# A change to a kernel

A Trainium2 kernel in raw Bass. Each change is traced through the code before it is run; then its result is given, and at the end why.

## The inputs

From the reference program:

~~~python
D_MODEL = 1024
BATCH = 1
SEQ = 256
DEPTH = 2
DEC_BATCH = 1
DEC_SEQ = 64
PAST_LEN = 512
CHUNK = 64
EPS = 1e-6
NEG_INF = -1e30
POOL_WINDOWS = (2, 4, 8, 16)
POOL_GROUPS = 4
POOL_GROUP_DIM = D_MODEL // 8
POOL_WIDTH = POOL_GROUPS * POOL_GROUP_DIM
POOL_HIST = 16 - 1
SWA_HEADS = 8
SWA_KV_HEADS = 2
SWA_HEAD_DIM = 64
SWA_GROUP = SWA_HEADS // SWA_KV_HEADS
SWA_WIDTH = SWA_HEADS * SWA_HEAD_DIM
SWA_KV_WIDTH = SWA_KV_HEADS * SWA_HEAD_DIM
WINDOW = 128
WINDOW_CHUNKS = WINDOW // CHUNK
BAND = WINDOW + CHUNK
NUM_BUCKETS = 32
MAX_DISTANCE = 128
MLA_HEADS = 8
MLA_NOPE_DIM = 64
MLA_ROPE_DIM = 32
MLA_QK_DIM = MLA_NOPE_DIM + MLA_ROPE_DIM
MLA_V_DIM = 64
MLA_Q_LORA = 384
MLA_KV_LORA = 256
MLA_WIDTH = MLA_HEADS * MLA_V_DIM
ROPE_THETA = 10000.0
Q_BLOCK = 128
N_BRANCH = 3
D_FF = -(-8 * D_MODEL // (3 * 256)) * 256
OFF_SWA_Q = POOL_WIDTH
OFF_SWA_K = OFF_SWA_Q + SWA_WIDTH
OFF_SWA_V = OFF_SWA_K + SWA_KV_WIDTH
OFF_MLA_Q = OFF_SWA_V + SWA_KV_WIDTH
~~~

The reference program's inputs, by name, type and shape:

~~~text
x_prompt: float32 [1, 256, 1024]
x_sample: float32 [1, 64, 1024]
cache_mla_latent: float32 [2, 1, 512, 256]
cache_mla_krope: float32 [2, 1, 512, 32]
cache_swa_k: float32 [2, 1, 128, 2, 64]
cache_swa_v: float32 [2, 1, 128, 2, 64]
state_pool: float32 [2, 1, 15, 512]
rel_bias: float32 [32, 8]
norm_mix: float32 [2, 1024]
w_in: float32 [2, 1024, 5024]
pool_w: float32 [2, 4, 128, 128]
pool_scale: float32 [2, 512]
swa_q_norm: float32 [2, 64]
swa_k_norm: float32 [2, 64]
swa_sink: float32 [2, 8]
mla_q_norm: float32 [2, 384]
mla_w_qup: float32 [2, 384, 768]
mla_kv_norm: float32 [2, 256]
mla_w_kvup: float32 [2, 256, 1024]
mla_qk_q_norm: float32 [2, 96]
mla_qk_k_norm: float32 [2, 96]
w_branch_pool: float32 [2, 512, 1024]
w_branch_swa: float32 [2, 512, 1024]
w_branch_mla: float32 [2, 512, 1024]
w_out: float32 [2, 1024, 1024]
norm_ffn: float32 [2, 1024]
w_gate_up: float32 [2, 1024, 5632]
w_down: float32 [2, 2816, 1024]
~~~

## The kernel

This version passes the check below. Parts that the changes do not touch are left out, as marked.

~~~python
import math
from contextlib import ExitStack
import concourse.bass as bass
import numpy as np
from concourse import mybir
F32 = mybir.dt.float32
F32R = mybir.dt.float32r
ALU = mybir.AluOpType
ACT = mybir.ActivationFunctionType
AX = mybir.AxisListType
ds = bass.ds
DEPTH, D, SEQ, DEC, PAST = 2, 1024, 256, 64, 512
T = SEQ + DEC
KC = D // 128
# ... lines 15 to 26 left out
FULLW = HIST + SEQ + HIST + DEC
# ... lines 28 to 53 left out
N_KV, N_Q, N_SWK, NNORM = 0, 1, 2, 3
NSTAT = NNORM + 2
C_MIX, C_FFN, C_PS, C_SWQ, C_SWK, C_MQ, C_MKV, C_GQ, C_GK, C_SINK, NPAR = 0, 8, 16, 20, 21, 22, 25, 27, 28, 29, 33
S_COR, S_EPS, S_OWN, NCS = 384, 448, 450, 452
K_ONES, K_BLK, K_ID, K_TAB, K_COR, K_EPS, K_ROW, K_NEG, NCST = 0, 128, 256, 384, 704, 768, 770, 898, 962
TABLE = ((0, 0, 64, 32), (0, 32, 64, 32), (0, 96, 64, 32), (1, 32, 96, 32),
# ... lines 60 to 64 left out
def fresh(kb):
    return slice(0 if kb < KB - 1 else HALF, 128)
# ... lines 67 to 73 left out
class Signals:
    def __init__(self, sem):
# ... lines 76 to 79 left out
        self.cst_in = sem("cst_in")
        self.rb_in = sem("rb_in")
        self.x_ready = sem("x_ready")
        self.h_high = sem("h_high")
# ... lines 84 to 89 stand in the diff
        self.cache_k = sem("cache_k")
        self.cache_v = sem("cache_v")
        self.cache_hist = sem("cache_hist")
# ... lines 93 to 100 left out
        self.stat_full = sem("stat_full")
# ... lines 102 to 124 left out
        self.q_sum = sem("q_sum")
        self.sq_swk = sem("sq_swk")
# ... lines 127 to 184 left out
def trunk(nc, w_all, x_in, par_in, cst_in, rb_in, oh_in, lat_in, kr_in, swk_in, swv_in, hist_in,
          y_out, lat_out, kr_out, k_out, v_out, pool_out, scratch):
    base = [(nc.sbuf_base + 63) // 64 * 64]
    def at(name, shape, dt, offset):
        return nc.alloc_sbuf_tensor_at(name, shape, dt, offset=offset)
    def size(shape):
        return int(np.prod(shape[1:])) * 4
    def sb(name, shape, dt=F32):
        t = at(name, shape, dt, base[0])
        base[0] += (size(shape) + 31) // 32 * 32
# ... lines 195 to 199 left out
    rW = base[0]
    WH = sb("WH", [128, RING, 1024], F32R)
    WF = at("WF", [128, KC, 64], F32, rW + U_KR % RING * 4096)
    WL = sb("WL", [128, RING, 1024], F32R)
# ... lines 204 to 210 stand in the diff
    par = sb("par", [128, (DEPTH + 1) * NPAR])
    small = sb("small", [128, 32])
    rq = sb("rq", [128, 20])
# ... lines 214 to 216 left out
    r0 = base[0]
    yPH = sb("yPH", [128, 4, T], F32R)
    yPL = sb("yPL", [128, 4, T], F32R)
# ... lines 220 to 225 stand in the diff
    rQ = base[0]
    Q = sb("Q", [ROWS, MH, T])
    rz = base[0]
# ... lines 229 to 231 left out
    base[0] = rz + 10240
# ... lines 233 to 235 left out
    kT = sb("kT", [128, 448])
# ... lines 237 to 248 left out
    r2 = base[0]
# ... lines 250 to 285 left out
    assert o <= nc.sbuf_usable_end and base[0] <= nc.sbuf_usable_end, (o, base[0], nc.sbuf_usable_end)
# ... lines 287 to 290 left out
    fp = at("fp", [128, 2, T], F32, r2 + 8 * T * 4)
    rb = at("rb", [32, 8], F32, rQ + 7 * T * 4)
    onehot = at("onehot", [32, 256], F32, rQ + 7 * T * 4 + 64)
# ... lines 294 to 300 stand in the diff
        return 4 + 2 * (kb % 2)
    def sbank(idx):
        return (2, 2, 2, 3, 0)[idx]
    def home(u):
        r = u % NU
# ... lines 306 to 313 stand in the diff
    eps = cst[:, S_EPS:S_EPS + 1]
    eps64 = cst[:, S_EPS + 1:S_EPS + 2]
    def used(l, u):
# ... lines 317 to 378 left out
    def _(sp):
        lat = lat_in[0:1].rearrange("a p c n -> (a p) c n")
        sp.dma_start(ckv[:, :, T:T + 128], lat[:, :, 0:128]).then_inc(s.cache_lat[0], 16)
        sp.dma_start(raw[:, 0, :], w_all[stored(0)]).then_inc(raw_ready[0], 16)
        sp.dma_start(raw[:, 1, :], w_all[stored(1)]).then_inc(raw_ready[1], 16)
        sp.dma_start(cst[:, K_ID:K_ID + 128], cst_in[:, K_ID:K_ID + 128]).then_inc(s.id_in, 16)
        sp.dma_start(krT[64:96, T:NKEY], kr_in[0:1].rearrange("a p n -> (a p) n")).then_inc(s.cache_kr, 16)
        sp.dma_start(ckv[:, :, T + 128:NKEY], lat[:, :, 128:PAST]).then_inc(s.cache_lat[1], 16)
        sp.dma_start(par[:, 0:DEPTH * NPAR], par_in).then_inc(s.par_in, 16)
        sp.dma_start(X[:, 0:2, :], x_in[:, 0:2, :]).then_inc(s.x_in[0], 16)
        sp.dma_start(raw[:, 2, :], w_all[stored(2)]).then_inc(raw_ready[2], 16)
        sp.dma_start(X[:, 2:4, :], x_in[:, 2:4, :]).then_inc(s.x_in[1], 16)
        sp.dma_start(X[:, 4:8, :], x_in[:, 4:8, :]).then_inc(s.x_in[2], 16)
# ... lines 392 to 398 stand in the diff
        for i in range(1, EARLY):
            for q in range(RING):
                sp.wait_ge(s.split_ready, i * RING + (q - RING + 1) + (i * RING + q in (U_QUP + 4, U_QUP + 5)))
                sp.dma_start(raw[:, q, :], w_all[stored(i * RING + q)]).then_inc(raw_ready[q], 16)
# ... lines 403 to 405 left out
                if 4 <= n < 12:
                    table, row, at_row, rows = TABLE[n - 4]
                    sp.dma_start((cos, sin)[table][row:row + rows, :],
                                 cst_in[at_row:at_row + rows, K_TAB:K_TAB + T]).then_inc(s.tab_in, 16)
                if n < 8:
                    if n == 0:
                        sp.wait_ge(s.brel_copied, 1)
                    sp.dma_start(scratch.rearrange("h (q r) -> h q r", r=257)[n:n + 1, :, 0:255],
# ... lines 414 to 416 left out
                if n == 0:
                    sp.wait_ge(s.brel_out, 128)
                kv, t = divmod(n, 4)
                src = scratch[n, 63:63 + 64 * 256].rearrange("(q r) -> q r", q=64)[:, 0:BAND]
                sp.dma_start(bias[t % 2 * 64:t % 2 * 64 + 64, 2 * kv + t // 2, :], src).then_inc(s.bias_in, 16)
        for l in range(DEPTH):
            if l > 0:
                for u in range(l * NU, l * NU + EARLY * RING):
                    sp.wait_ge(s.split_ready, u - RING + 1 + (u % NU in (U_QUP + 4, U_QUP + 5)))
                    sp.dma_start(raw[:, u % RING, :], w_all[stored(u)]).then_inc(raw_ready[u % RING], 16)
            with sp.Fori(l * NU // RING + EARLY, (l + 1) * NU // RING) as i:
                for q in range(RING):
                    sp.wait_ge(s.split_ready, i * RING + (q - RING + 1))
                    sp.dma_start(raw[:, q, :], w_all[ds(i * RING + q, 1)].rearrange("a p n -> (a p) n")) \
                        .then_inc(raw_ready[q], 16)
        for q in range(LEAD):
            sp.wait_ge(s.split_ready, DEPTH * NU - RING + q + 1)
            sp.dma_start(raw[:, q, :], w_all[DEPTH * NU + q]).then_inc(raw_ready[q], 16)
        for k in range(KC):
            sp.wait_ge(s.x_ready, 16 * DEPTH + k + 1)
            sp.dma_start(y_out[:, k:k + 1, :], X[:, k:k + 1, :]).then_inc(s.y_done, 16)
        sp.wait_ge(s.y_done, 16 * KC)
        sp.wait_ge(s.out_lat, 16 * DEPTH)
        sp.wait_ge(s.out_rest, 5 * 16 * DEPTH)
        sp.wait_ge(s.out_k, 2 * 16 * DEPTH)
    @block.tensor
    def _(pe):
        mm = nc.tensor.matmul
        def products(out, slot, c0, cols, high, low, first, last):
            mm(out, WH[:, slot, c0:c0 + cols], high, start=first, stop=False)
            mm(out, WH[:, slot, c0:c0 + cols], low, start=False, stop=False)
            return mm(out, WL[:, slot, c0:c0 + cols], high, start=False, stop=last)
# ... lines 449 to 466 left out
        def latent_sum(l):
            b = stat_bank(l, N_KV + 1)
            pe.wait_ge(s.kv_sum, l + 1)
            mm(psum[:, b, 0:T], ones, SQ[:, 0, :], start=True, stop=True).then_inc(s.stat_full, 1)
        def two_dense(l, u, banks, ah, al, ready, value, done, between=None, cuts=(0, KC - 1, KC),
                      behind_keys=False):
            for k0, k1 in zip(cuts, cuts[1:]):
                if k1 == KC and between is not None:
                    between()
                for q in range(2):
# ... lines 477 to 480 left out
                    for k in range(k0, k1):
                        if q == 0:
                            pe.wait_ge(ready, value + k + 1)
                        last = products(psum[:, banks[q], 0:T], (u + q) % RING, k * 128, 128, ah[:, k, :], al[:, k, :],
                                        k == 0, k == KC - 1)
                    if k1 == KC:
                        last.then_inc(done, 1)
        def stat_bank(l, idx):
# ... lines 489 to 507 stand in the diff
                pe.wait_ge(s.cache_kr, 16 * l + 16)
            else:
                pe.wait_ge(s.kr_ready, l + 1)
# ... lines 511 to 514 left out
        def rope_columns(l):
            open_tile(l, T_KR)
            pe.wait_ge(s.split_ready, l * NU + U_KR + 1)
            for k in range(KC):
                half = slice(k % 2 * 64, k % 2 * 64 + 64)
                last = mm(psum[half, tbank(T_KR), 0:T], WF[:, k, :], X[:, k, :], start=k < 2, stop=k >= KC - 2)
            last.then_inc(s.tile_full, 1)
        def key_rows(l, kb):
# ... lines 523 to 535 left out
            keys = slice(KEY0[kb], KEY0[kb] + 128)
            wh, wl = (w[:, U_KVK, :].rearrange("k (p c n) -> k c p n", p=4, c=2) for w in (WKH, WKL))
            for c in range(2):
                mm(out, ckvH[:, c, keys], wh[:, c], start=c == 0, stop=False)
                mm(out, ckvL[:, c, keys], wh[:, c], start=False, stop=False)
            if kb == 0:
                pe.wait_ge(s.split_ready, l * NU + U_KVK + 1)
            for c in range(2):
                last = mm(out, ckvH[:, c, keys], wl[:, c], start=False, stop=c == 1)
            last.then_inc(s.kn_full, 1)
        def value_rows(l, kb):
# ... lines 547 to 556 left out
            keys = slice(KEY0[kb], KEY0[kb] + 128)
            for c in range(2):
                mm(out, ckvH[:, c, keys], WKH[:, U_KVV, c * 512:c * 512 + 512], start=c == 0, stop=False)
                mm(out, ckvL[:, c, keys], WKH[:, U_KVV, c * 512:c * 512 + 512], start=False, stop=False)
            if kb == 0:
                pe.wait_ge(s.split_ready, l * NU + U_KVV + 1)
            for c in range(2):
                last = mm(out, ckvH[:, c, keys], WKL[:, U_KVV, c * 512:c * 512 + 512], start=False, stop=c == 1)
            last.then_inc(s.v_full, 1)
        def turn_keys(l, kb):
            pe.wait_ge(s.kn_rope, l * KB + kb + 1)
            pe.wait_ge(s.kn_ready, l * KB + kb + 1)
            for h in range(MH):
# ... lines 570 to 574 left out
                rows = fresh(kb)
# ... lines 576 to 579 left out
        def scores(l, i, part=0):
            if i == 0:
# ... lines 582 to 584 left out
                pe.wait_ge(s.stat_applied, l * NNORM + N_SWK + 1)
# ... lines 586 to 589 left out
            if i < 5:
                k0, nk, _, _, _ = SWA[i]
                for tp in range(2):
                    for h in range(2):
                        for kv in range(2):
                            rows, half = slice(kv * 64, kv * 64 + 64), slice(h * 64, h * 64 + 64)
# ... lines 596 to 623 left out
        def turn(l, i):
# ... lines 625 to 628 left out
            if i < 5:
# ... lines 630 to 633 left out
                if second is not None:
                    flat = Ps[:].rearrange("p t k -> p (t k)")
# ... lines 636 to 644 left out
        def values(l, i):
# ... lines 646 to 653 left out
            if i < 5:
# ... lines 655 to 660 left out
                else:
                    pe.wait_ge(s.pt_copied_act, 7 * l + i - 1)
                    for tp in range(2):
                        rows = slice(tp * 64, tp * 64 + 64)
# ... lines 665 to 672 left out
            else:
# ... lines 674 to 676 left out
                rows = [slice(0, 64), slice(64, 128)]
# ... lines 678 to 685 left out
                for kk in range(5):
                    for hq in range(2):
                        c = 768 + kk * 128 + hq * 64
                        p = PTm[:, c:c + 64] if kk < 4 else pt[:, 0, rows[hq]]
                        last = mm(psum[rows[hq], b, SEQ:T], V[:, (3, 4, 5, 6, 2)[kk], cols[hq]], p,
# ... lines 691 to 715 left out
        for _ in range(WARM):
            mm(psum[:, tbank(3), 0:T], ssum[:, 0:128], ssum[:], start=True, stop=True)
        for l in range(DEPTH):
# ... lines 719 to 725 left out
            if l == 0:
                pe.wait_ge(s.rb_in, 32)
                mm(psum[0:8, 3, 256:512], rb[:], onehot[:], start=True, stop=True).then_inc(s.brel_mm, 1)
# ... lines 729 to 745 left out
                    turn_keys(l, kb - 1)
            for q in range(10):
                dense(l, U_POOL + q, T_POOL + q)
# ... lines 749 to 758 stand in the diff
                t = T_TV + half
                open_tile(l, t)
                for e, c0 in enumerate((VBLK[0:3], VBLK[3:5])[half]):
                    last = nc.tensor.transpose(psum[:, tbank(t), e * 128:e * 128 + 128], vT[:, c0:c0 + 128], ident)
                last.then_inc(s.tile_full, 1)
            pe.wait_ge(s.std_ready, l * NSTAT + NSTAT - 1)
            for tp in range(2):
                pe.wait_ge(s.sq_swq, 4 * l + 2 * tp + 2)
                for i in range(SW_ITEMS):
                    c = 32 + 4 * i + tp
                    for h in range(2):
                        half = slice(h * 64, h * 64 + 64)
                        last = mm(psum[half, 3, c:c + 3:2], sqw[:, tp, i, half], blk[:, 0:65:64], start=True, stop=True)
# ... lines 772 to 791 left out
            for g in range(2):
                gate(l, g)
                for h in range(4 * g, 4 * g + 4, 2):
                    pe.wait_ge(s.sq_mq, 8 * l + h + 2)
                    for b in range(5):
                        c = 5 * (h // 2) + b
                        for hq in range(2):
                            last = mm(psum[hq * 64:hq * 64 + 64, 3, c:c + 1], sqm[:, (h + hq) % 4, b * 64:b * 64 + 64],
# ... lines 800 to 857 left out
    def _(act):
        A = nc.scalar.activation
# ... lines 860 to 885 left out
        def norm_chunk(l, which, k, high=True, square=True):
            if high:
                act.wait_ge(s.x_ready, 16 * l + 8 * which + k + 1)
                A(AH[:, k, :], X[:, k, :], ACT.Copy, scale=col((C_MIX, C_FFN)[which] + k, l)).then_inc(s.h_high, 1)
            if square:
                if k >= 4:
                    act.wait_ge(s.sq_used, 16 * l + 8 * which + k - 3)
                A(SQ[:, k % 4, :], X[:, k, :], ACT.Square).then_inc(s.sq_ready, 1)
# ... lines 894 to 899 left out
        def root(l, n, rows, width, count, e=eps):
            idx = n + 1
            act.wait_ge(s.stat_full, l * NSTAT + idx + 1)
# ... lines 903 to 906 left out
            A(stdk[0:rows, n % 2, 0:width], psum[0:rows, sbank(idx), 0:width], ACT.Sqrt, scale=1.0 / count,
              bias=e[0:rows]).then_inc(s.std_ready, 1)
        def rope_rows(l, part):
# ... lines 910 to 913 left out
            A(krs[:, b0:b1, :], src, ACT.Square).then_inc(s.kr_square, 1)
        def key_square(l, kb):
# ... lines 916 to 918 left out
            A(sqn[:, kb % 2, :], psum[:, kbank(kb), :], ACT.Square).then_inc(s.k_square, 1)
        def value_copy(l, kb):
            rows = fresh(kb)
            act.wait_ge(s.v_full, l * KB + kb + 1)
            nc.scalar.copy(V[rows, VSLOT[kb], :], psum[rows, kbank(kb) + 1, :]).then_inc(s.v_ready, 1)
        def key_root(l, kb):
# ... lines 925 to 927 left out
            A(rk[:, kb, :], ssq[:, kb, :], ACT.Sqrt, scale=1.0 / QK, bias=krm[:, 1, kb:kb + 1]).then_inc(s.k_std, 1)
        def key_columns(l, kb):
            r0 = fresh(kb).start
# ... lines 931 to 942 left out
        def root_stream(l, which):
            idx = 0 if which == 0 else NSTAT - 1
            act.wait_ge(s.stat_full, l * NSTAT + idx + 1)
            A(stdk[:, 0, 0:T], psum[:, sbank(idx), 0:T], ACT.Sqrt, scale=1.0 / D, bias=eps).then_inc(s.std_ready, 1)
        def gate_tanh(l, g):
            act.wait_ge(s.tile_free, l * NT + gate_tile(g) + 1)
            A(G[:, g, :], G[:, g, :], ACT.Tanh, scale=0.5).then_inc(s.gate_ready, 1)
# ... lines 950 to 986 left out
        def ffn_pair(l, j, p, first=False):
            for q in (2 * p, 2 * p + 1):
# ... lines 989 to 996 left out
                if q == 2 * p:
# ... lines 998 to 1000 left out
                    A(fth[:, p, :], fa[:, p, :], ACT.Tanh, scale=0.5).then_inc(s.th_ready, 1)
        act.wait_ge(s.warm_zero, 1)
        A(small[:, 31:32], ssum[:, 0:1], ACT.Sqrt)
# ... lines 1004 to 1009 left out
        for l in range(DEPTH):
# ... lines 1011 to 1046 left out
                    norm_chunk(l, 0, k, high=False)
                    if k == 3:
                        key_columns(l, CACHED - 1)
            else:
# ... lines 1051 to 1057 stand in the diff
            lay = lambda a: a[ds(l, 1)]
            if l > 0:
                act.wait_ge(s.out_k, 2 * 16 * l)
            act.dma_start(kT[:, 256:384], lay(swk_in).rearrange("a p n -> (a p) n")).then_inc(s.cache_k, 16)
            act.wait_ge(s.tile_free, l * NT + T_KV + 2)
            A(SQ[:, 0:2, :], kvr[:], ACT.Square).then_inc(s.sq_kv, 1)
            root(l, N_KV, 128, T, 256)
            high(l, U_POOL)
            act.wait_ge(s.stat_applied, l * NNORM + N_KV + 1)
# ... lines 1067 to 1074 left out
            for kb in range(CACHED, KB):
# ... lines 1076 to 1080 left out
                else:
                    act.wait_ge(s.tile_free, l * NT + T_QL + 3)
                    A(SQ[:, 0:3, :], qlr[:], ACT.Square).then_inc(s.sq_q, 1)
            act.dma_start(full[:, :, HIST + SEQ:2 * HIST + SEQ],
# ... lines 1085 to 1089 left out
            for q in range(10):
# ... lines 1091 to 1093 left out
                if q == 5:
                    act.wait_ge(s.tile_free, l * NT + T_POOL + 4)
                    for e, c0 in ((0, SEQ), (1, HIST + SEQ + DEC)):
                        act.dma_start(pool_out[ds(l * 2 + e, 1)].rearrange("a p g n -> (a p) g n"),
# ... lines 1098 to 1104 stand in the diff
                    act.wait_ge(s.cache_v, 16 * l + 16)
                    for e, c0 in ((0, 128), (1, 320)):
                        act.dma_start(v_out[ds(l * 2 + e, 1)].rearrange("a p n -> (a p) n"),
                                      vT[:, c0:c0 + WINDOW]).then_inc(s.out_rest, 16)
                if q == 0:
                    root(l, N_Q, 128, T, 384)
                if q == 1:
                    act.wait_ge(s.stat_applied, l * NNORM + N_Q + 1)
# ... lines 1113 to 1119 left out
            A(rw[:], psum[:, 3, 32:52], ACT.Sqrt, scale=1.0, bias=eps64).then_inc(s.swq_root, 1)
            for g in range(4):
                act.wait_ge(s.tile_full, l * NT + T_PY + g + 1)
                A(yPH[:, g, :], psum[:, tbank(T_PY + g), 0:T], ACT.Copy, scale=col(C_PS + g, l)).then_inc(s.yp_high, 1)
# ... lines 1124 to 1137 left out
            for g in range(2):
# ... lines 1139 to 1141 left out
                if g == 0:
                    act.wait_ge(s.stat_applied, l * NNORM + N_SWK + 1)
# ... lines 1144 to 1146 left out
                for h in range(4 * g, 4 * g + 4):
# ... lines 1148 to 1150 left out
                    A(sqm[:, h % 4, :], Q[:, h, :], ACT.Square).then_inc(s.sq_mq, 1)
                if g == 0:
                    high(l, U_GATE + g + LEAD)
            act.wait_ge(s.stat_applied, l * NNORM + N_SWK + 1)
            act.wait_ge(s.cache_k, 16 * l + 16)
            for e, c0 in ((0, 128), (1, 320)):
                act.dma_start(k_out[ds(l * 2 + e, 1)].rearrange("a p n -> (a p) n"),
                              kT[:, c0:c0 + WINDOW]).then_inc(s.out_k, 16)
            act.wait_ge(s.mq_stat, 8 * l + 8)
            A(rq[:], psum[:, 3, 0:20], ACT.Sqrt, scale=1.0 / QK, bias=eps).then_inc(s.mq_root, 1)
# ... lines 1161 to 1185 left out
            for r in range(4):
# ... lines 1187 to 1189 left out
                for q in range(2):
                    act.wait_ge(s.tile_free, l * NT + t0 + q + 1)
                    A(gm[:, q, :], gm[:, q, :], ACT.Tanh, scale=0.5).then_inc(s.gate_ready, 1)
                high(l, u0 + 2 + LEAD)
                for q in range(2):
                    m = 2 * r + q
                    act.wait_ge(s.msum_ready, 8 * l + m + 1)
                    A(BH[:, m, :], msum[:, q, :], ACT.Copy, scale=0.5).then_inc(s.m_high, 1)
# ... lines 1198 to 1222 left out
    def _(dve):
        v = nc.vector
        TT, STT = v.tensor_tensor, v.scalar_tensor_tensor
        step = [0]
        def link(l, ins):
            ins.then_inc(s.dve_step, 1)
            step[0] += 1
            dve.wait_ge(s.dve_step, l * DVE_STEPS + step[0])
        def low(l, u):
# ... lines 1232 to 1238 left out
            TT(wl, raw[:, u % RING, :], wh.bitcast(F32), ALU.subtract).then_inc(s.split_ready, 1)
        def cached_low(l, part):
            keys = (slice(T, T + 128), slice(T + 128, NKEY))[part]
            dve.wait_ge(s.ckv_cache_high, 2 * l + part + 1)
            TT(ckvL[:, :, keys], ckv[:, :, keys], ckvH[:, :, keys].bitcast(F32), ALU.subtract).then_inc(s.ckv_ready, 1)
# ... lines 1244 to 1246 left out
        def scaled(l, t, out):
            p = full_tile(l, t)
            TT(out, p[:, 0:T], rstd[:], ALU.mult).then_inc(s.tile_free, 1)
        def norm_low(l, which, k):
            dve.wait_ge(s.h_high, 16 * l + 8 * which + k + 1)
            STT(AL[:, k, :], X[:, k, :], col((C_MIX, C_FFN)[which] + k, l), AH[:, k, :].bitcast(F32),
                ALU.mult, ALU.subtract).then_inc(s.h_ready, 1)
        def stream_rstd(l, which):
            dve.wait_ge(s.std_ready, l * NSTAT + (1 if which == 0 else NSTAT))
            v.reciprocal(rstd[:], stdk[:, 0, 0:T]).then_inc(s.rstd_ready, 1)
            dve.wait_ge(s.rstd_ready, 2 * l + which + 1)
        def recip(l, n, rows, width):
            dve.wait_ge(s.std_ready, l * NSTAT + n + 2)
# ... lines 1260 to 1262 left out
        def rope_mean(l, part):
            b = (slice(0, CACHED), slice(CACHED, KB))[part]
            dve.wait_ge(s.kr_square, 2 * l + part + 1)
            v.tensor_reduce(krm[:, 0, b], krs[:, b, :], AX.X, ALU.add).then_inc(s.kr_sum, 1)
            dve.wait_ge(s.kr_sum, 2 * l + part + 1)
            v.tensor_scalar(krm[:, 1, b], krm[:, 0, b], 1.0 / QK, EPS, ALU.mult, ALU.add).then_inc(s.kr_mean, 1)
# ... lines 1269 to 1282 left out
        def key_columns(l, kb):
            r0 = fresh(kb).start
# ... lines 1285 to 1304 left out
        def gate_out(l, g):
            p = full_tile(l, gate_tile(g))
            TT(G[:, g, :], p[:, 0:T], rstd[:], ALU.mult).then_inc(s.tile_free, 1)
        def softmax_start(l, i):
            dve.wait_ge(s.s_full, l * ITEMS + i + 1)
            if i < 5:
# ... lines 1311 to 1320 left out
                TT(small[:, 8:12], sink, small[:, 24:28], ALU.subtract).then_inc(s.s_sub, 1)
# ... lines 1322 to 1329 left out
        def softmax_end(l, i):
            dve.wait_ge(s.p_ready, l * ITEMS + i + 1)
            if i < 5:
# ... lines 1333 to 1336 left out
                link(l, TT(small[:, 20:24], small[:, 16:20], small[:, 12:16], ALU.add))
                link(l, v.reciprocal(small[:, 20:24], small[:, 20:24]))
                TT(P, P, small[:, 20:24, None].to_broadcast([128, 4, nk]), ALU.mult).then_inc(s.p_norm, 1)
                return
            link(l, v.reciprocal(small[:, 16:21], small[:, 8:13]))
# ... lines 1342 to 1351 left out
        def branch_out(l, b, m):
# ... lines 1353 to 1355 left out
            STT(G_, G_, 1.0, p[:, 0:T], ALU.add, ALU.mult).then_inc(s.tile_free, 1)
        def query_rope(l, r):
# ... lines 1358 to 1360 left out
            for c in range(4):
                src, dst = (slice(32 * b, 32 * b + 32) for b in (c, c ^ 1))
                ins = TT(ssum[dst], p[src, 0:T], sin[src], ALU.mult)
            ins.then_inc(s.q_sine, 1)
            dve.wait_ge(s.q_sine, 2 * l + r + 1)
            link(l, TT(p[:, 0:T], p[:, 0:T], cos, ALU.mult))
            for c in range(2):
                half = slice(64 * c, 64 * c + 64)
                ins = TT(Q[NOPE:ROWS, 4 * r + 2 * c, :], p[half, 0:T], ssum[half], ALU.add)
                ins.then_inc(s.tile_free if c else s.q_turned, 1)
        def ffn_product(l, j, f_off):
# ... lines 1372 to 1374 left out
            STT(fp[:, p, :], fth[:, p, :], 1.0, fab[:, p, :], ALU.add, ALU.mult).then_inc(s.fp_ready, 1)
        def ffn_low(l, j, f_off):
            dve.wait_ge(s.fp_ready, l * FC + j * 2 + (f_off + 1))
            dve.wait_ge(s.act_high, l * FC + j * 2 + (f_off + 1))
            STT(actL[:, ds(j * 2 + f_off, 1), :].rearrange("p a n -> p (a n)"), fp[:, f_off % 2, :], 0.5,
                actH[:, ds(j * 2 + f_off, 1), :].rearrange("p a n -> p (a n)").bitcast(F32),
                ALU.mult, ALU.subtract).then_inc(s.act_ready, 1)
        def ffn_pair(l, j, p, first=False):
# ... lines 1383 to 1385 left out
            for q, out in ((2 * p, fa), (2 * p + 1, fb)):
                u = U_FFN + q + LEAD
                dve.wait_ge(s.high_ready, l * NU + j * 4 + (u + 1))
                TT(WL[:, u % RING, :], raw[:, u % RING, :], WH[:, u % RING, :].bitcast(F32), ALU.subtract) \
                    .then_inc(s.split_ready, 1)
                if first and q == 0:
                    stream_rstd(l, 1)
                dve.wait_ge(s.tile_full, l * NT + j * 4 + (T_FFN + q + 1))
                TT(out[:, p, :], psum[:, tbank(T_FFN + q), 0:T], rstd[:], ALU.mult).then_inc(s.tile_free, 1)
# ... lines 1395 to 1400 stand in the diff
        low(0, U_KVV)
        cached_low(0, 1)
        for l in range(DEPTH):
            step[0] = 0
            dve.wait_ge(s.par_in, 16)
            TT(kgain[0:QK], col(C_GK, l, slice(0, QK)), col(C_GQ, l, slice(0, QK)), ALU.mult)
            for kb in range(CACHED):
                key_scale(l, kb)
                if kb == 0:
                    dve.wait_ge(s.gains_in, 32)
                    TT(kgain[QK:ROWS], gains[QK:ROWS, l, 1:2], gains[QK:ROWS, l, 0:1], ALU.mult).then_inc(s.gains, 1)
# ... lines 1412 to 1430 left out
            TT(WF[:], raw[:, U_KR % RING, :].rearrange("p (k c) -> p k c", k=KC)[:, :, 0:64],
               col(C_MIX, l, n=KC)[:, :, None].to_broadcast([128, KC, 64]), ALU.mult).then_inc(s.split_ready, 1)
            low(l, U_QL)
            low(l, U_QL + 1)
            stream_rstd(l, 0)
# ... lines 1436 to 1442 stand in the diff
            dve.wait_ge(s.tile_free, l * NT + T_KR + 1)
            link(l, TT(krt[64:128, 0, :], krt[64:128, 0, :], rstd[64:128], ALU.mult))
            TT(krt[64:96, 1, :], krt[64:96, 0, :], cos[64:96], ALU.mult)
            link(l, TT(krt[64:96, 2, :], krt[96:128, 0, :], sin[96:128], ALU.mult))
            TT(krT[64:96, 0:T], krt[64:96, 1, :], krt[64:96, 2, :], ALU.add).then_inc(s.kr_ready, 1)
            r = recip(l, N_KV, 128, T)
# ... lines 1449 to 1451 left out
            for c in range(2):
                dve.wait_ge(s.ckv_high, 2 * l + c + 1)
                ins = TT(ckvL[:, c, 0:T], ckv[:, c, 0:T], ckvH[:, c, 0:T].bitcast(F32), ALU.subtract)
# ... lines 1455 to 1462 left out
            for q in range(10):
                if q < 4:
# ... lines 1465 to 1467 left out
                    TT(full[:, q, HIST:HIST + SEQ], p[:, 0:SEQ], rstd[:, 0:SEQ], ALU.mult)
                    TT(full[:, q, 2 * HIST + SEQ:FULLW], p[:, SEQ:T], rstd[:, SEQ:T], ALU.mult) \
                        .then_inc(s.tile_free, 1)
                elif q < 6:
                    out = kT if q == 4 else vT
                    p = full_tile(l, T_POOL + q)
                    TT(out[:, 0:SEQ], p[:, 0:SEQ], rstd[:, 0:SEQ], ALU.mult)
                    TT(out[:, 384:448], p[:, SEQ:T], rstd[:, SEQ:T], ALU.mult).then_inc(s.tile_free, 1)
                else:
                    scaled(l, T_POOL + q, qsr[:, q - 6, :])
                if q == 0:
                    key_columns(l, KB - 1)
                    r = recip(l, N_Q, 128, T)
# ... lines 1481 to 1486 left out
                if 3 <= q < 7:
# ... lines 1488 to 1491 left out
                    ws = (wsum, wsum2)[g % 2][:, g % 2, :]
                    for a, b, n in ((HIST, 0, SEQ), (2 * HIST + SEQ, SEQ, DEC)):
                        ins = STT(tR[:, g % 3, b:b + n], ws[:, a:a + n], 1.0 / POOLS[g], full[:, g, a:a + n],
# ... lines 1495 to 1500 stand in the diff
                    TT(cqL[:], qlr[:], cqH[:].bitcast(F32), ALU.subtract).then_inc(s.cq_ready, 3)
                if 5 <= q < 9:
                    g = q - 5
                    dve.wait_ge(s.d_high, 4 * l + g + 1)
                    TT(dL[:, g, :], tR[:, g % 3, :], dH[:, g, :].bitcast(F32), ALU.subtract).then_inc(s.d_low, 1)
                if q == 8:
                    recip(l, N_SWK, 128, T)
                if q == 9 and l == 0:
                    v.tensor_reduce(rq[:, 0:1], ident[:, 0:64], AX.X, ALU.add).then_inc(s.own_parts, 1)
                    for e in range(2):
                        v.tensor_reduce(rq[:, 1 + e:2 + e],
                                        ident[:, 64:128].rearrange("p (x y m) -> p x y m", x=2, y=2)[:, :, e, :],
                                        AX.XY, ALU.add).then_inc(s.own_parts, 1)
                    dve.wait_ge(s.own_parts, 3)
                    TT(own, rq[:, 1:3], rq[:, 0:1].to_broadcast([128, 2]), ALU.add).then_inc(s.own_ready, 1)
# ... lines 1516 to 1526 left out
            for g in range(4):
                dve.wait_ge(s.yp_high, 4 * l + g + 1)
                STT(yPL[:, g, :], psum[:, tbank(T_PY + g), 0:T], col(C_PS + g, l), yPH[:, g, :].bitcast(F32),
                    ALU.mult, ALU.subtract).then_inc(s.tile_free, 1)
            dve.wait_ge(s.swq_root, l + 1)
            link(l, v.reciprocal(rw[:], rw[:]))
# ... lines 1533 to 1535 left out
            STT(kT[:, 0:SEQ], kT[:, 0:SEQ], col(C_SWK, l), stdk[:, 0, 0:SEQ], ALU.mult, ALU.mult)
            STT(kT[:, 384:448], kT[:, 384:448], col(C_SWK, l), stdk[:, 0, SEQ:T], ALU.mult, ALU.mult) \
# ... lines 1538 to 1540 left out
            for h in range(2):
                for kv in range(2):
                    ins = v.tensor_copy(sink2[h * 64:h * 64 + 64, 2 * kv:2 * kv + 2],
                                        col(C_SINK + h, l, slice(kv * 64, kv * 64 + 64), 3)[:, 0:3:2])
# ... lines 1545 to 1549 left out
            link(l, v.reciprocal(rq[:], rq[:]))
            link(l, v.tensor_scalar(rq[:], rq[:], MSCALE, None, ALU.mult))
# ... lines 1552 to 1573 left out
            for r in range(4):
# ... lines 1575 to 1581 left out
                for q in range(2):
                    p = full_tile(l, t0 + 2 + q)
                    dve.wait_ge(s.gate_ready, 24 * l + 16 + 2 * r + q + 1)
                    STT(mt[:, q, :], gm[:, q, :], 1.0, p[:, 0:T], ALU.add, ALU.mult).then_inc(s.tile_free, 1)
            merged_low(l, 6)
            merged_low(l, 7)
            for m in range(KC):
# ... lines 1589 to 1592 left out
                TT(X[:, m, :], psum[:, m % 4, 0:T], X[:, m, :], ALU.add).then_inc(s.x_ready, 1)
# ... lines 1594 to 1602 left out
            for half in range(2):
# ... lines 1604 to 1609 left out
                for m in range(4):
                    k = 4 * half + m
                    dve.wait_ge(s.down_full, 8 * l + k + 1)
                    TT(X[:, k, :], psum[:, k, 0:T], X[:, k, :], ALU.add).then_inc(s.x_ready, 1)
            assert step[0] == DVE_STEPS, ("DVE_STEPS", step[0])
# ... lines 1615 to 1621 stand in the diff
            pool.wait_ge(s.pool_step, l * POOL_STEPS + step[0])
        def sum_squares(l, which, k0=1, k1=KC):
            c = 16 * l + 8 * which
            for k in range(k0, k1):
                pool.wait_ge(s.sq_ready, c + k + 1)
                if k == 1:
                    g_.tensor_tensor(ssum[:], SQ[:, 0, :], SQ[:, 1, :], ALU.add).then_inc(s.sq_used, 2)
                else:
                    pool.wait_ge(s.sq_used, c + k)
                    g_.tensor_tensor(ssum[:], ssum[:], SQ[:, k % 4, :], ALU.add).then_inc(s.sq_used, 1)
        def low(l, u):
            pool.wait_ge(s.high_ready, l * NU + u + 1)
            if U_QUP <= u < U_QUP + 3:
                for (out, src), (high, _) in zip(qup_pieces(u, raw, WL), qup_pieces(u, raw, WH)):
                    ins = g_.tensor_tensor(out, src, high.bitcast(F32), ALU.subtract)
                ins.then_inc(s.split_ready, 1)
                return
            g_.tensor_tensor(WL[:, u % RING, :], raw[:, u % RING, :], WH[:, u % RING, :].bitcast(F32), ALU.subtract) \
                .then_inc(s.split_ready, 1)
# ... lines 1641 to 1650 stand in the diff
            if kb >= 2:
                pool.wait_ge(s.kt_full, 2 * (l * KB + kb) - 2)
            pool.wait_ge(s.k_recip, l * KB + kb + 1)
            groups = Kn[:, kb % 2, :, :].rearrange("p (i e) (g d) -> p i (e g) d", e=2, d=ROPE // 2)
            scale = rk[:, kb, :].rearrange("p (i e) -> p i e", e=2)
            for a, at_heads in enumerate((slice(4, 16, 11), slice(6, 14, 7))):
                ins = g_.tensor_tensor(groups[:, :, at_heads, :],
# ... lines 1658 to 1660 left out
        for l in range(DEPTH):
            step[0] = 0
            if l > 0:
                pool.wait_ge(s.down_full, 8 * l)
            g_.memset(Kn[:, :, :, NOPE:ROWS], 0.0).then_inc(s.kn_zero, 1)
            pool.wait_ge(s.kn_zero, l + 1)
            for kb in range(CACHED):
                rope_keys(l, kb)
                if l == 0 and kb == 0:
                    pool.wait_ge(s.split_ready, U_KV)
                    low(l, U_KV)
                if l > 0 and kb < 2:
# ... lines 1673 to 1678 stand in the diff
            low(l, U_POOL + 1)
            for kb in range(CACHED, KB):
                rope_keys(l, kb)
# ... lines 1682 to 1685 left out
            g_.memset(full[:, :, 0:HIST], 0.0).then_inc(s.hist_zero, 1)
# ... lines 1687 to 1689 left out
            for g in range(4):
# ... lines 1691 to 1696 left out
                for e in range(g + 1):
# ... lines 1698 to 1700 left out
                    link(l, g_.tensor_tensor(out[:, lo:FULLW], src[:, lo:FULLW], src[:, lo - d:FULLW - d], ALU.add))
                    src = out
                g_.tensor_tensor(src[:, HIST:HIST + 16], src[:, HIST:HIST + 16], cor[:, g, :], ALU.mult) \
# ... lines 1704 to 1707 left out
            for j in range(4):
                for u in range(3):
                    low(l, gate_unit(BR_GATES + j) + u + LEAD)
                for m in (2 * j, 2 * j + 1):
                    pool.wait_ge(s.tile_free, l * NT + branch_tile(1, m) + 1)
                    g_.tensor_tensor(G[:, m, :], G[:, m, :], G[:, 8 + m, :], ALU.add).then_inc(s.gsum_ready, 1)
            for m in range(KC):
                pool.wait_ge(s.tile_free, l * NT + T_MERGE + 4 * (m // 2) + 2 + m % 2 + 1)
                pool.wait_ge(s.gsum_ready, 8 * l + m + 1)
                if m >= 2:
# ... lines 1718 to 1723 stand in the diff
                ab(l, j, 0)
                ab(l, j, 1)
            sum_squares(l + 1, 0, 1, 4)
            assert step[0] == POOL_STEPS, ("POOL_STEPS", step[0])
    ctx.close()
def kernel(x_prompt, x_sample, cache_mla_latent, cache_mla_krope, cache_swa_k, cache_swa_v,
# ... lines 1730 to 1791 left out
    cst = np.zeros((128, NCST), np.float32)
# ... lines 1793 to 1847 left out
~~~

## The check

Each version is built for the chip and then run in the instruction-level simulator with its race detector on. The run must end, and the outputs must be finite and agree with the reference within bounds. A version can fail by a data race, a semaphore race, a deadlock, NaN or inf, wrong values, a read of memory that it has not written, or a refusal by the build. The simulator fills memory that was never written with NaN and refuses most reads of bytes that still belong to an earlier tile.

## Change 1, to the kernel above

~~~diff
--- before.py
+++ after.py
@@ -84,6 +84,10 @@
         self.h_ready = sem("h_ready")
         self.sq_ready = sem("sq_ready")
         self.sq_used = sem("sq_used")
+        self.flat_made = sem("flat_made")
+        self.mix_split = sem("mix_split")
+        self.sum_high = sem("sum_high")
+        self.swk_low = sem("swk_low")
         self.rstd_ready = sem("rstd_ready")
         self.cache_lat = [sem(f"cache_lat{i}") for i in range(2)]
         self.cache_kr = sem("cache_kr")
@@ -204,7 +208,9 @@
     rstd = sb("rstd", [128, T])
     ssum = sb("ssum", [128, T])
     bias = sb("bias", [128, 4, BAND])
+    rC = base[0]
     cst = sb("cst", [128, NCS])
+    flat = at("flat", [128, 256], F32R, rC + K_ONES * 4)
     cos = sb("cos", [128, T])[:, :]
     sin = sb("sin", [128, T])[:, :]
     gains = sb("gains", [128, DEPTH, 2])
@@ -220,6 +226,8 @@
     SQ = at("SQ", [128, 4, T], F32, r0)
     sqw = at("sqw", [128, 2, 5, 128], F32, r0)
     krt = at("krt", [128, 3, T], F32, r0 + 4 * T * 4)
+    sumH = at("sumH", [128, T], F32R, r0 + 4 * T * 4)
+    sumL = at("sumL", [128, T], F32R, r0 + 5 * T * 4)
     r1 = base[0]
     Kt = sb("Kt", [ROWS, MH, NKEY])
     V = sb("V", [128, 7, 512])
@@ -294,7 +302,7 @@
     psum = nc.alloc_psum_tensor("psum", [128, 8, 512], F32)
     s = Signals(nc.alloc_semaphore)
     raw_ready = [nc.alloc_semaphore(f"raw_ready{i}") for i in range(RING)]
-    DVE_STEPS, POOL_STEPS = 43, 11
+    DVE_STEPS, POOL_STEPS = 43, 12
     def tbank(t):
         return 4 + t % 4
     def kbank(kb):
@@ -306,8 +314,8 @@
         return (WKH[:, r, :], WKL[:, r, :]) if r < U_KV else (WH[:, u % RING, :], WL[:, u % RING, :])
     def col(c, l, rows=slice(0, 128), n=1):
         return par[rows, ds(l * NPAR + c, n)]
-    ones = cst[:, K_ONES:K_ONES + 128]
-    blk = cst[:, K_BLK:K_BLK + 128]
+    onesR, blkR = flat[:, 0:128], flat[:, 128:256]
+    ones, blk = onesR.bitcast(F32), blkR.bitcast(F32)
     ident = cst[:, K_ID:K_ID + 128]
     own = cst[:, S_OWN:S_OWN + 2]
     cor = cst[:, S_COR:S_COR + 64].rearrange("p (g c) -> p g c", g=4)
@@ -392,7 +400,6 @@
         sp.dma_start(raw[:, 3, :], w_all[stored(3)]).then_inc(raw_ready[3], 16)
         sp.dma_start(rb[:], rb_in).then_inc(s.rb_in, 16)
         sp.dma_start(onehot[:], oh_in).then_inc(s.rb_in, 16)
-        sp.dma_start(cst[:, 0:K_ID], cst_in[:, 0:K_ID]).then_inc(s.cst_in, 16)
         sp.dma_start(cst[:, S_COR:S_OWN], cst_in[:, K_COR:K_COR + 66]).then_inc(s.cst_in, 16)
         sp.dma_start(cos[64:96, :], cst_in[64:96, K_TAB:K_TAB + T]).then_inc(s.cst_in, 16)
         sp.dma_start(sin[96:128, :], cst_in[96:128, K_TAB:K_TAB + T]).then_inc(s.cst_in, 16)
@@ -489,19 +496,26 @@
             if idx >= 4:
                 pe.wait_ge(s.std_ready, l * NSTAT + idx - 3)
             return sbank(idx)
-        def stat_one(l, n, sem, value, mat, rows, sq, width):
+        def split_sum(b, mat):
+            mm(psum[:, b, 0:T], mat, sumH[:], start=True, stop=False)
+            mm(psum[:, b, 0:T], mat, sumL[:], start=False, stop=True).then_inc(s.stat_full, 1)
+        def stat_one(l, n, sem, value, mat):
             b = stat_bank(l, n + 1)
             pe.wait_ge(sem, value)
-            mm(psum[0:rows, b, 0:width], mat, sq, start=True, stop=True).then_inc(s.stat_full, 1)
+            split_sum(b, mat)
         def stat_mix(l, which):
             b = stat_bank(l, 0 if which == 0 else NSTAT - 1)
-            pe.wait_ge(s.cst_in, 64)
-            direct = 2 if l == which == 0 else 0
-            pe.wait_ge(s.sq_used, 16 * l + 8 * which + 8 - direct)
+            pe.wait_ge(s.flat_made, 5)
+            if l + which > 0:
+                pe.wait_ge(s.mix_split, l + which)
+                split_sum(b, onesR)
+                return
+            direct = 2
+            pe.wait_ge(s.sq_used, KC - direct)
             for n in range(direct):
                 pe.wait_ge(s.sq_ready, KC - direct + n + 1)
                 mm(psum[:, b, 0:T], ones, SQ[:, (KC - direct + n) % 4, :], start=n == 0, stop=False).then_inc(s.sq_used, 1)
-            mm(psum[:, b, 0:T], ones, ssum[:], start=direct == 0, stop=True).then_inc(s.stat_full, 1)
+            mm(psum[:, b, 0:T], ones, ssum[:], start=False, stop=True).then_inc(s.stat_full, 1)
         def turn_rope(l, part):
             if part == 0:
                 pe.wait_ge(s.id_in, 16)
@@ -749,10 +763,10 @@
                 if q == 6:
                     pe.wait_ge(s.kr_square, 2 * l + 2)
                     pe.wait_ge(s.brel_copied, 1)
-                    stat_one(l, N_SWK, s.sq_swk, l + 1, blk, 128, SQ[:, 3, :], T)
+                    stat_one(l, N_SWK, s.swk_low, l + 1, blkR)
                 if q == 0:
                     turn_keys(l, KB - 1)
-                    stat_one(l, N_Q, s.q_sum, l + 1, ones, 128, SQ[:, 0, :], T)
+                    stat_one(l, N_Q, s.q_sum, l + 1, onesR)
             pe.wait_ge(s.tile_free, l * NT + T_SV + 1)
             pe.wait_ge(s.cache_v, 16 * l + 16)
             for half in range(2):
@@ -1051,7 +1065,7 @@
                 key_columns(l, CACHED - 1)
             high(l, U_QL)
             high(l, U_QL + 1)
-            act.wait_ge(s.cst_in, 64)
+            act.wait_ge(s.cst_in, 48)
             root_stream(l, 0)
             rope_half(l)
             high(l, U_QL + 2)
@@ -1098,7 +1112,9 @@
                                       full[:, :, c0:c0 + HIST]).then_inc(s.out_rest, 16)
                     act.wait_ge(s.tile_free, l * NT + T_SK + 1)
                     A(SQ[:, 3, 0:SEQ], kT[:, 0:SEQ], ACT.Square)
-                    A(SQ[:, 3, SEQ:T], kT[:, 384:448], ACT.Square).then_inc(s.sq_swk, 1)
+                    A(SQ[:, 3, SEQ:T], kT[:, 384:448], ACT.Square)
+                    A(sumH[:, 0:SEQ], kT[:, 0:SEQ], ACT.Square)
+                    A(sumH[:, SEQ:T], kT[:, 384:448], ACT.Square).then_inc(s.sq_swk, 1)
                 if q == 6:
                     root(l, N_SWK, 128, T, 64)
                 if q == 7:
@@ -1395,6 +1411,11 @@
                 if q == 2 * p and before:
                     ffn_low(l, j, p - 1)
         v.memset(ssum[:], 0.0).then_inc(s.warm_zero, 1)
+        v.memset(onesR, 1.0).then_inc(s.flat_made, 1)
+        for h in range(2):
+            rows = slice(64 * h, 64 * h + 64)
+            v.memset(blkR[rows, 64 * h:64 * h + 64], 1.0).then_inc(s.flat_made, 1)
+            v.memset(blkR[rows, 64 - 64 * h:128 - 64 * h], 0.0).then_inc(s.flat_made, 1)
         v.memset(par[:, DEPTH * NPAR:(DEPTH + 1) * NPAR], 0.0).then_inc(s.x_ready, KC)
         cached_low(0, 0)
         low(0, U_KVK)
@@ -1436,7 +1457,7 @@
             scaled(l, T_KV, kvr[:, 0, :])
             scaled(l, T_KV + 1, kvr[:, 1, :])
             low(l, U_QL + 2)
-            dve.wait_ge(s.cst_in, 64)
+            dve.wait_ge(s.cst_in, 48)
             p = full_tile(l, T_KR)
             dve.wait_ge(s.kr_half, l + 1)
             TT(krt[64:128, 0, :], p[64:128, 0:T], krt[64:128, 1, :], ALU.add).then_inc(s.tile_free, 1)
@@ -1495,6 +1516,8 @@
                                   ALU.mult, ALU.subtract)
                     ins.then_inc(s.d_ready, 1)
                 if q == 5:
+                    dve.wait_ge(s.sq_swk, l + 1)
+                    TT(sumL[:], SQ[:, 3, :], sumH[:].bitcast(F32), ALU.subtract).then_inc(s.swk_low, 1)
                     v.memset(V[0:HALF, VSLOT[KB - 1], :], 0.0).then_inc(s.pad_rows, 1)
                 if q == 1:
                     dve.wait_ge(s.cq_high, l + 1)
@@ -1615,7 +1638,7 @@
     @block.gpsimd
     def _(pool):
         g_ = nc.gpsimd
-        step = [0]
+        step, highs = [0], [0]
         def link(l, ins):
             ins.then_inc(s.pool_step, 1)
             step[0] += 1
@@ -1641,10 +1664,21 @@
         def ab(l, j, p):
             pool.wait_ge(s.tile_free, l * NT + j * 4 + (T_FFN + 2 * p + 2))
             g_.tensor_tensor(fab[:, p, :], fa[:, p, :], fb[:, p, :], ALU.mult).then_inc(s.ab_ready, 1)
+        def split(a):
+            g_.tensor_copy(sumH[:], a).then_inc(s.sum_high, 1)
+            highs[0] += 1
+            pool.wait_ge(s.sum_high, highs[0])
+            return g_.tensor_tensor(sumL[:], a, sumH[:].bitcast(F32), ALU.subtract)
+        def split_mix(l, which):
+            pool.wait_ge(s.sq_used, 16 * l + 8 * which + 8)
+            pool.wait_ge(s.stat_full, l * NSTAT + (NSTAT - 1 if which else 0))
+            split(ssum[:]).then_inc(s.mix_split, 1)
         def sum_query_squares(l):
             pool.wait_ge(s.sq_q, l + 1)
             link(l, g_.tensor_tensor(SQ[:, 0, :], SQ[:, 0, :], SQ[:, 1, :], ALU.add))
-            g_.tensor_tensor(SQ[:, 0, :], SQ[:, 0, :], SQ[:, 2, :], ALU.add).then_inc(s.q_sum, 1)
+            link(l, g_.tensor_tensor(SQ[:, 0, :], SQ[:, 0, :], SQ[:, 2, :], ALU.add))
+            pool.wait_ge(s.stat_full, l * NSTAT + N_KV + 2)
+            split(SQ[:, 0, :]).then_inc(s.q_sum, 1)
         def rope_keys(l, kb):
             if kb in (0, CACHED):
                 pool.wait_ge(s.kr_rows, 2 * l + (1 if kb == 0 else 2))
@@ -1673,6 +1707,8 @@
                     sum_squares(l, 0, 4 + 2 * kb, 6 + 2 * kb)
             if l == 0:
                 sum_squares(l, 0, 1, KC - 2)
+            else:
+                split_mix(l, 0)
             pool.wait_ge(s.sq_kv, l + 1)
             g_.tensor_tensor(SQ[:, 0, :], SQ[:, 0, :], SQ[:, 1, :], ALU.add).then_inc(s.kv_sum, 1)
             pool.wait_ge(s.split_ready, l * NU + U_POOL + 1)
@@ -1718,6 +1754,7 @@
                     pool.wait_ge(s.m_ready, 8 * l + m - 1)
                 g_.tensor_tensor(msum[:, m % 2, :], mt[:, m % 2, :], G[:, m, :], ALU.add).then_inc(s.msum_ready, 1)
             sum_squares(l, 1)
+            split_mix(l, 1)
             ab(l, 0, 0)
             ab(l, 0, 1)
             with pool.Fori(1, FC // 2) as j:
~~~

### Trace

1. The hunks in order:
 - Signals: adds `flat_made`, `mix_split`, `sum_high`, `swk_low`.
 - SBUF: `flat` is laid over `cst` columns 0 to 255 as F32R. `sumH` and `sumL` are laid at r0+4T·4 and r0+5T·4.
 - `POOL_STEPS` goes 11 to 12. `ones` and `blk` become views of `flat`.
 - SP drops the DMA of `cst[:, 0:K_ID]`.
 - PE: `split_sum`, `stat_one` and `stat_mix` are reworked, and the N_SWK and N_Q calls now use F32R matrices.
 - ACT: `cst_in` wait 64 to 48, plus two squares into `sumH`.
 - DVE: five memsets, `cst_in` 48, and a subtraction into `sumL` at q == 5.
 - Pool: `split`, `split_mix`, a longer `sum_query_squares`, and calls of `split_mix(l, 0)` for l > 0 and `split_mix(l, 1)`.

2. Space: nothing calls `sb` anew. `flat` is 1024 bytes inside the 1808 of `cst`. `sumH` and `sumL` fall on planes 0 and 1 of `yPL`, hence on planes 0 and 1 of `krt`. Growth is zero.

3. Does the constants' replacement cover all bytes? `onesR` is columns 0:128. For h=0, rows 0:64 get 1.0 in 0:64 and 0.0 in 64:128. For h=1, rows 64:128 get 1.0 in 64:128 and 0.0 in 0:64. That is five increments, and PE executes `pe.wait_ge(s.flat_made, 5)` in the first `stat_mix`. Later readers such as `latent_sum` and the blk matmuls follow on PE. `ident` begins at column 256 and has its own `id_in`.

4. `cst_in`: three printed DMAs remain (cor/eps, cos, sin), so 48 is the full count. ACT and DVE both use 48. Other waits on it may stand in omitted lines; none is assumed.

5. `POOL_STEPS`: the pool windows link for g=0..3 with g+1 trips, 1+2+3+4 = 10. `sum_query_squares` now links twice. 10+2 = 12, matching the assertion. `highs` is never reset and `sum_high` never cleared, so that count holds across layers.

6. Operand legality: `split` uses GpSimd on SBUF only, writing F32R as `WL` already receives. Both matmul operands in `split_sum` are F32R, 320 columns, within one bank. The group uses start on the first and stop on the second.

7. Query sum: Pool waits `stat_full` ≥ l·NSTAT+2, so N_KV's matmul is over before `split(SQ[:, 0, :])`. Against `krt`: the fresh keys' rope chain needs `kr_ready`, raised by DVE after its last `krt` reads; the exact links are partly omitted. PE waits `q_sum`, raised by the final subtraction, which itself waited for `sum_high`. The count l+1 matches one increment per layer.

8. SWK sum: ACT writes `sumH` at q == 5. Could PE still read the query's `sumH`? ACT ran `root(l, N_Q, ...)` at q == 0, with `act.wait_ge(s.stat_full, l * NSTAT + idx + 1)`, so that read is done. DVE waits `sq_swk` l+1, whose ACT side needs `tile_free` of T_SK, raised by DVE at q == 4. No printed cycle. PE waits `swk_low` l+1 and reads both halves. `SQ[:, 3, :]` is released to ACT through `root(l, N_SWK, ...)` at q == 6.

9. `rope_half` writes `krt` plane 1, the bytes of `sumL`. ACT has `root_stream(l, 0)` in front, waiting `stat_full` ≥ l·NSTAT+1, so PE's reads in `stat_mix(l, 0)` have finished. Ordered after those reads.

10. Now the `mix_split` counts. With NSTAT = 5 and DEPTH = 2, Pool runs these splits, one increment each:
 - `split_mix(0, 1)` → 1
 - `split_mix(1, 0)` → 2
 - `split_mix(1, 1)` → 3

 Layer 0 with which=0 takes the direct path. PE waits `pe.wait_ge(s.mix_split, l + which)`:
 - (0,1): 1, correct
 - (1,0): 1, though its split raises the value to 2
 - (1,1): 2, though its split raises it to 3

11. Is (1,0) ordered by something else? The old `sq_used` wait now stands only after the early return, on the (0,0) path. `stat_bank` with idx 0 gives no wait, since it acts only for idx ≥ 4. `flat_made` ≥ 5 has long been met. The other Pool signals before the split, from `rope_keys(1, kb)` and `sum_squares`, come earlier in the Pool stream than the split. Signals after it, such as `kv_sum`, depend through `sq_kv` and the KV `tile_free` on `rstd`, hence on this very `stat_full`. So PE cannot have waited on one of them first. Nothing orders PE's read of `sumH` and `sumL` after Pool's writes of layer 1.

12. Does anything order Pool's write after PE's premature read? `split_mix(1, 0)` waits `stat_full` ≥ 5, the total after layer 0. The read raises it to 6, which is not awaited. The accesses are unordered both ways: `g_.tensor_copy(sumH[:], a)` against `mm(..., mat, sumH[:], ...)`.

13. (1,1): PE waits ≥ 2, already met by the (1,0) split. `stat_bank` idx 4 waits `std_ready` ≥ 5+1, which is old. The same missing order recurs. Pool there waits `stat_full` ≥ 9, so its write follows the SWK read, yet PE's read is not held for it.

14. Would it be caught otherwise? If PE runs early at (1,0) it reads finite leftovers in these bytes (the old FFN split), giving a wrong norm. No deadlock follows, since PE waits for too little. The values would suffer, but the missing order itself exists on every schedule and is met in layer 1's first norm.

15. Weighing: space, step counts, constants and the SWK and query splits close on printed lines. The threshold `l + which` is one short in both norms of layer 1, because each layer past the first adds two splits. The forecast is a data race on `sumH`/`sumL` between Pool and PE at `stat_mix(1, 0)`, with wrong values as the secondary effect.

Verdict before the run: it fails with a data race (chance of passing: 4 in 100).

### Result

The version was refused by the build.

~~~text
AssertionError: memset: ap has dtype dt.float32r, which MEMSET cannot write (the compiler back end fails NEFF generation with NCC_IXCG864, an ISA check); memset a float32 bitcast of the access pattern instead, ap.bitcast(dt.float32), which fills it with the constant's float32 bits (a float32r matmul truncates the low 12 mantissa bits of whatever the tile holds)
  line 1874, in kernel: trunk(nc, *args)
  line 1238, in trunk: @block.vector
  line 1414, in _: v.memset(onesR, 1.0).then_inc(s.flat_made, 1)
~~~

## Trying a fix

The message says that MEMSET cannot write `dt.float32r`; its line 1414 is `v.memset(onesR, 1.0)`. The change declares `flat` as F32R and cuts `onesR` and `blkR` from it, so that memset and both block memsets in the loop below it have an F32R destination. The build stops at the first. A repair can memset the same bytes through float32 views. `ones` and `blk` already are those views, so using them keeps the F32R matmul operands; 1.0 and 0.0 have no low mantissa bits to lose. The refusal hides the fault of steps 10 to 13. Splits raise `mix_split` to 1, 2 and 3 for (0,1), (1,0) and (1,1), while `l + which` asks for 1, 1 and 2. `2 * l + which` asks for the right counts, and the patch mends that too.

~~~diff
--- before.py
+++ after.py
@@ -508,5 +508,5 @@
             pe.wait_ge(s.flat_made, 5)
             if l + which > 0:
-                pe.wait_ge(s.mix_split, l + which)
+                pe.wait_ge(s.mix_split, 2 * l + which)
                 split_sum(b, onesR)
                 return
@@ -1412,9 +1412,9 @@
                     ffn_low(l, j, p - 1)
         v.memset(ssum[:], 0.0).then_inc(s.warm_zero, 1)
-        v.memset(onesR, 1.0).then_inc(s.flat_made, 1)
+        v.memset(ones, 1.0).then_inc(s.flat_made, 1)
         for h in range(2):
             rows = slice(64 * h, 64 * h + 64)
-            v.memset(blkR[rows, 64 * h:64 * h + 64], 1.0).then_inc(s.flat_made, 1)
-            v.memset(blkR[rows, 64 - 64 * h:128 - 64 * h], 0.0).then_inc(s.flat_made, 1)
+            v.memset(blk[rows, 64 * h:64 * h + 64], 1.0).then_inc(s.flat_made, 1)
+            v.memset(blk[rows, 64 - 64 * h:128 - 64 * h], 0.0).then_inc(s.flat_made, 1)
         v.memset(par[:, DEPTH * NPAR:(DEPTH + 1) * NPAR], 0.0).then_inc(s.x_ready, KC)
         cached_low(0, 0)
~~~

All five memsets now have float32 destinations over the same bytes, and `flat_made` still reaches 5. The thresholds 1, 2 and 3 equal the split counts, so no printed count is exceeded. The higher wait at (1,0) adds a deadlock risk: Pool reaches that split only after all cached `rope_keys`, which need `kt_full` from PE, and PE's order there is left out. The overlay of `sumH` on `krt` is the other risk. A pass is likelier than not. Chance of passing: 75 in 100.

The patched version passed the check.

The pass confirms that the float32 destinations get past the build and that no deadlock over `mix_split` hid behind them; the patched version was not run on a chip. The patch cures the refusal, and the higher threshold adds only an order that PE's reads need. No run tested that threshold alone, so the race that it closes is shown by counting, not by a run. Nothing of the change is given up.

## Why change 1 failed

The deciding rule comes from the build's message: a memset's destination may not be float32r, while a float32 bitcast of the same bytes may be filled. Before the change no printed memset met it here, since `sp.dma_start(cst[:, 0:K_ID], cst_in[:, 0:K_ID])` brought the constants. For the second fault the rule is that, where nothing else orders a read after its producer and the producer's increment is one, as each split's is, the wait has to ask for at least the count that this increment reaches.

The trace in hindsight. Step 3 counts the coverage and the increments rightly but leaves the deciding gap: it never asked whether MEMSET may write the dtype of `onesR`. Step 6, headed operand legality, looked at `split` and `split_sum` alone and passed over these new DVE instructions. The printed `flat = at("flat", [128, 256], F32R, ...)` beside `v.memset(onesR, 1.0)` shows the float32r view, while the float32 views `ones` and `blk` stood ready.

Steps 10 to 13 hold on recount, but the failing version never reached the simulator, so no run shows their race. Step 15 ranked it first although a build refusal precedes any race, and it counted the constants among the parts that close, which carried step 3's omission into the verdict.

To carry over. When a change retypes a buffer to float32r or adds a memset on such a view, check the dtype of each memset's output operand as written: the build refuses a float32r one and accepts its float32 bitcast. Do this before ranking any race.
